# A change to a kernel

A Trainium2 kernel in raw Bass. Each change is traced through the code before it is run; then its result is given, and at the end why.

## The inputs

From the reference program:

~~~python
D_MODEL = 1024
BATCH = 1
SEQ = 512
DEPTH = 1
HEAD_DIM = 64
RWKV_HEADS = 8
RWKV_DIM = RWKV_HEADS * HEAD_DIM
LORA_W = 64
LORA_A = 64
LORA_G = 128
RWKV_COLS = 3 * RWKV_DIM + LORA_W + LORA_A + LORA_G
ATTN_PATTERNS = ((128, 1), (512, 4), (2048, 16))
ATTN_HEADS_PER_GROUP = 4
ATTN_HEADS = ATTN_HEADS_PER_GROUP * len(ATTN_PATTERNS)
ATTN_DIM = ATTN_HEADS * HEAD_DIM
ATTN_COLS = 3 * ATTN_DIM
ATTN_OUT_DIM = ATTN_HEADS_PER_GROUP * HEAD_DIM
ROT_DIM = HEAD_DIM // 4
ROPE_THETA = 500000.0
N_BRANCH = 2
IN_COLS = RWKV_COLS + ATTN_COLS + N_BRANCH * D_MODEL
MOE_GROUPS = 4
EXPERTS_PER_GROUP = 8
N_EXPERTS = MOE_GROUPS * EXPERTS_PER_GROUP
TOP_K_INNER = 2
D_EXPERT = D_MODEL // 2
MOE_BLOCK = 128
NORM_EPS = 1e-6
GN_EPS = 64e-5
DEPTH_2 = 2
CHUNK = 64
N_HEADS_A = 8
N_IDX_HEADS = 8
D_IDX = 64
TOPK_MAX = 256
Q_BLOCK = 128
N_HEADS_B = 8
N_PAST_CHUNKS = 8
BAND = (N_PAST_CHUNKS + 1) * CHUNK
REL_LO = -(CHUNK - 1)
REL_HI = 256
N_REL = REL_HI - REL_LO + 1
EPS = 1e-6
def setup_inputs(seed=0):
    out = dict(first_inputs(seed))
    for name, value in second_inputs(seed + 1).items():
        if name != "x":
            out[name + "_2"] = value
    return out
def setup_inputs(seed=0):
    import zlib
    import numpy as np
    out = dict(_drawn_inputs(seed))
    spreads = {}
    factors = {'gn_w': 2.832,
     'q_norm_g': 8.0,
     'k_norm_g': 8.0,
     'b_merge': 4.344,
     'b_router_group': 4.395,
     'b_router_expert': 3.527,
     'g_mix_2': 8.0,
     'b_in_2': 7.071,
     'qn_a_2': 8.0,
     'kn_a_2': 8.0,
     'qn_b_2': 8.0,
     'kn_b_2': 8.0,
     'rel_bias_2': 8.0,
     'g_ffn_2': 6.74}
    for name, (base, spread) in spreads.items():
        noise = np.random.default_rng([zlib.crc32(name.encode()), seed]).standard_normal(out[name].shape)
        drawn = base * np.exp(spread * noise) if base else spread * noise
        out[name] = jnp.asarray(drawn.astype(out[name].dtype))
    for name, factor in factors.items():
        out[name] = (out[name] * factor).astype(out[name].dtype)
    return out
~~~

## The kernel

This version passes the check below. Parts that the changes do not touch are left out, as marked.

~~~python
from contextlib import ExitStack
import numpy as np
import concourse.bass as bass
from concourse import mybir
F32 = mybir.dt.float32
I32 = mybir.dt.int32
ALU = mybir.AluOpType
ACT = mybir.ActivationFunctionType
AX = mybir.AxisListType.X
NEG = -1e30
SENT = -3e38
EPS = 1e-6
COLS = {}
_n = 0
for _name, _w in [("norm1", 8), ("mup", 14), ("mun", 14), ("wd0", 8), ("ag0", 8), ("kk", 4), ("ka", 4), ("rk", 4),
                  ("bm", 16), ("norm2", 8), ("c", 8),
                  ("bada0", 48), ("gmix0", 8), ("gffn0", 8), ("bg0", 16),
                  ("bada1", 48), ("gmix1", 8), ("gffn1", 8), ("bg1", 16)]:
    COLS[_name] = (_n, _w)
    _n += _w
NCOLS = _n
CONS = {}
_n = 0
for _name, _w in [("ident", 128), ("ones", 128), ("blk", 128), ("ist", 64), ("US", 64), ("LS", 64), ("UI", 64),
                  ("LI", 64), ("DU", 64), ("DL", 64), ("OU", 64), ("OL", 64), ("reset", 512), ("invf", 8),
                  ("chunk", 128), ("before", 128), ("tok", 4)]:
    CONS[_name] = (_n, _w)
    _n += _w
NCONS = _n
def constants():
    c = np.zeros((128, NCONS), np.float32)
    def put(name, v):
        o, w = CONS[name]
        c[:, o:o + w] = v
    p = np.arange(128)[:, None]
    q = np.arange(128)[None, :]
    put("ident", p == q)
    put("ones", 1.0)
    put("blk", (p // 64) == (q // 64))
    r = p % 64
    t = np.arange(64)[None, :]
    same = (r // 16) == (t // 16)
    put("ist", r == t)
    put("US", r < t)
    put("LS", r > t)
    put("UI", r <= t)
    put("LI", r >= t)
    put("DU", (r < t) & same)
    put("DL", (r > t) & same)
    put("OU", (r < t) & ~same)
    put("OL", (r > t) & ~same)
    put("reset", (np.arange(512)[None, :] % 64 != 0) * 1.0)
    half = np.arange(8, dtype=np.float32)
    put("invf", (np.float32(500000.0) ** (-(half * np.float32(2.0 / 16)))).astype(np.float32)[None, :])
    put("chunk", np.where((p < 64) & (q >= 64), NEG, 0.0))
    put("before", p < q)
    put("tok", p + 128 * np.arange(4)[None, :])
    rel = p - (np.arange(896)[None, :] - 384)
    a = np.abs(rel)
    m = [(a <= 64), (a <= 256) & (a % 4 == 0), (a <= 1024) & (a % 16 == 0)]
    toe = np.stack([np.where(x, 0.0, NEG) for x in m], 1).astype(np.float32).reshape(128, 3 * 896)
    return c, toe
class Sem:
    def __init__(self, handle, step):
        self.h, self.step, self.v = handle, step, 0
class Engine:
    def __init__(self, sem):
        self.sem, self.q, self.seen = sem, [], {}
def flat(deps):
    for d in deps:
        if d is None:
            continue
        if isinstance(d, list):
            yield from flat(d)
        else:
            yield d
def wait(eng, deps):
    for sem, v in flat(deps):
        if eng.seen.get(id(sem), 0) < v:
            eng.seen[id(sem)] = v
            eng.q.append(lambda e, s=sem, v=v: e.wait_ge(s.h, v) and None)
def op(eng, fn, *deps):
    wait(eng, deps)
    eng.sem.v += 1
    eng.q.append(lambda e: fn(e).then_inc(eng.sem.h, 1))
    return (eng.sem, eng.sem.v)
def program(nc, T, out, dbg=None):
    ctx = ExitStack()
    sem_n = [0]
    def newsem(step=1):
        sem_n[0] += 1
        return Sem(ctx.enter_context(nc.semaphore(f"s{sem_n[0]}")), step)
    PE, V, A, G, SP = (Engine(newsem()) for _ in range(5))
    TOP = 52000
    arena = ctx.enter_context(nc.sbuf_tensor("arena", [128, TOP], F32))
    psum = ctx.enter_context(nc.psum_tensor("psum", [128, 8, 512], F32))
    pos = [0]
    def al(*shape):
        n = int(np.prod(shape))
        a = arena[:, pos[0]:pos[0] + n]
        pos[0] += n
        assert pos[0] <= TOP, pos[0]
        if len(shape) == 2:
            a = a.rearrange("p (a b) -> p a b", a=shape[0])
        if len(shape) == 3:
            a = a.rearrange("p (a b c) -> p a b c", a=shape[0], b=shape[1])
        return a
    def v(fn, *deps):
        return op(V, fn, (V.sem, V.sem.v), *deps)
    def s(fn, *deps):
        return op(A, fn, (A.sem, A.sem.v), *deps)
    def mm(items, *deps):
        def fn(e):
            for o, l, r, a, b in items:
                i = e.matmul(o, l, r, start=a, stop=b)
            return i
        return op(PE, fn, *deps)
    def tp(items, *deps):
        def fn(e):
            for o, i_ in items:
                i = e.transpose(o, i_, ident)
            return i
        return op(PE, fn, *deps)
    def dma(eng, sem, o, i, *deps):
        wait(eng, deps)
        sem.v += 16
        eng.q.append(lambda e: e.dma_start(o, i).then_inc(sem.h, 16))
        return (sem, sem.v)
    def barrier():
        pts = [(x.sem, x.sem.v) for x in (PE, V, A, G)]
        for x in (PE, V, A, G):
            wait(x, pts)
    free = [None] * 8
    turn = [0]
    held = set()
    def bank():
        while turn[0] % 8 in held:
            turn[0] += 1
        i = turn[0] % 8
        turn[0] += 1
        return i, psum[:, i, :], free[i]
    NW = 3
    ring = al(NW, 4096)
    wsem = [newsem(16) for _ in range(NW)]
    wfree = [None] * NW
    wturn = [0]
    nring = [NW]
    def wload(src, nk, w):
        i = wturn[0] % nring[0]
        wturn[0] += 1
        view = ring[:, i, 0:nk * w].rearrange("p (k n) -> p k n", k=nk)
        t = dma(SP, wsem[i], view, src.rearrange("(k p) n -> p k n", p=128), wfree[i])
        return i, view, t
    cpool = [newsem(16) for _ in range(12)]
    cturn = [0]
    def small(o, i, *deps):
        dma(G, cpool[cturn[0]], o, i, *deps)
    def load_done():
        c = cpool[cturn[0]]
        cturn[0] = (cturn[0] + 1) % len(cpool)
        n = cpool[cturn[0]]
        wait(G, [(n, n.v)])
        return (c, c.v)
    def small1(o, i, *deps):
        small(o, i, *deps)
        return load_done()
    def tt(o, a, b, f, *deps):
        return v(lambda e: e.tensor_tensor(o, a, b, f), *deps)
    def ts(o, a, s1, s2, f1, f2=None, *deps):
        if f2 is None:
            return v(lambda e: e.tensor_scalar(o, a, s1, s2, f1), *deps)
        return v(lambda e: e.tensor_scalar(o, a, s1, s2, f1, f2), *deps)
    def stt(o, a, sc, b, f1, f2, *deps):
        return v(lambda e: e.scalar_tensor_tensor(out=o, in0=a, scalar=sc, in1=b, op0=f1, op1=f2), *deps)
    def act(o, a, f, *deps, **kw):
        return s(lambda e: e.activation(o, a, f, **kw), *deps)
    def red(o, a, f, *deps):
        return v(lambda e: e.tensor_reduce(o, a, AX, f), *deps)
    def cp(o, a, *deps):
        return v(lambda e: e.tensor_copy(o, a), *deps)
    def acp(o, a, *deps):
        return s(lambda e: e.activation(o, a, ACT.Copy), *deps)
    M, AD, SU, MX = ALU.mult, ALU.add, ALU.subtract, ALU.max
    con = al(NCONS)
    colb = al(NCOLS)
    X = al(4, 1024)
    hT = al(8, 512)
    small(con, T["con"])
    small(colb, T["cols"])
    small(X, T["x"][0].rearrange("(t p) d -> p t d", p=128))
    C0 = load_done()
    def K(name, lo=0, hi=None):
        o, w = CONS[name]
        return con[:, o + lo:o + (w if hi is None else hi)]
    def col(name, i):
        return colb[:, COLS[name][0] + i:COLS[name][0] + i + 1]
    ident = K("ident")
    cact = al(8)
    mods = al(96)
    arow = al(512)
    persistent = pos[0]
    def bc(a, n):
        return a.unsqueeze(1).to_broadcast([a.shape[0], n, a.shape[1]])
    def bci(a, w):
        return a.unsqueeze(2).to_broadcast([a.shape[0], a.shape[1], w])
    def rsqrt(o, a, scale, eps, *deps):
        ts(o, a, scale, eps, M, AD, *deps)
        act(o, o, ACT.Sqrt, (V.sem, V.sem.v))
        return v(lambda e: e.reciprocal(o, o), (A.sem, A.sem.v))
    def norm_T(scale, shift, *deps):
        m = pos[0]
        ss = al(4)
        rs = al(4)
        xn = al(4, 1024)
        for t in range(4):
            q = act(xn[:, t, :], X[:, t, :], ACT.Square, *deps, accum_out=ss[:, t:t + 1])
        q = rsqrt(rs, ss, 1.0 / 1024, EPS, q)
        for t in range(4):
            q = ts(xn[:, t, :], X[:, t, :], rs[:, t:t + 1], None, M, None, q)
        for k in range(8):
            i, b, f = bank()
            p = tp([(b[:, t * 128:(t + 1) * 128], xn[:, t, k * 128:(k + 1) * 128]) for t in range(4)], q, f, C0)
            if shift is None:
                free[i] = ts(hT[:, k, :], b, scale(k), None, M, None, p)
            else:
                free[i] = ts(hT[:, k, :], b, scale(k), shift(k), M, AD, p)
        pos[0] = m
        return (V.sem, V.sem.v)
    filler = [None]
    def work(n=1):
        for _ in range(n):
            if filler[0] is not None and next(filler[0], "end") == "end":
                filler[0] = None
    def gemm_T(src, w, evac, *deps):
        nk = src.shape[0] // 128
        sl, W, t = wload(src, nk, w)
        for cb in range(w // 128):
            i, b, f = bank()
            p = mm([(b, W[:, k, cb * 128:(cb + 1) * 128], hT[:, k, :], k == 0, k == nk - 1) for k in range(nk)],
                   t, f, *deps)
            free[i] = evac(cb, b, p)
        wfree[sl] = (PE.sem, PE.sem.v)
    def gemm_N(XT, src, w, evac, *deps, background=0):
        nk = src.shape[0] // 128
        sl, W, t = wload(src, nk, w)
        for tb in range(4):
            i, b, f = bank()
            p = mm([(b[:, 0:w], XT[:, k, tb * 128:(tb + 1) * 128], W[:, k, :], k == 0, k == nk - 1)
                    for k in range(nk)], t, f, *deps)
            free[i] = evac(tb, b[:, 0:w], p)
            work(background)
        wfree[sl] = (PE.sem, PE.sem.v)
    flip = [0]
    def evac_copy(o, b, p):
        flip[0] ^= 1
        return acp(o, b, p) if flip[0] else cp(o, b, p)
    def allpts():
        return [(V.sem, V.sem.v), (A.sem, A.sem.v)]
    def rope_tables(posi):
        cs = al(4, 8)
        sn = al(4, 8)
        m = pos[0]
        pf = al(4)
        ang = al(4, 8)
        k = al(4, 8)
        pi_ = al(4).bitcast(I32)
        small(pi_, posi)
        cp(pf, pi_, load_done())
        tt(ang, bci(pf, 8), bc(K("invf"), 4), M, C0)
        for o, off in ((sn, 0.0), (cs, 1.0)):
            ts(k, ang, float(np.float32(1 / (2 * np.pi))), 12582912.0, M, AD)
            ts(k, k, 12582912.0, None, SU)
            c1 = 6.28125
            c2 = float(np.float32(np.round((2 * np.pi - c1) * 2 ** 20) / 2 ** 20))
            c3 = float(np.float32(2 * np.pi - c1 - c2))
            stt(o, k, -c1, ang, M, AD)
            stt(o, k, -c2, o, M, AD)
            stt(o, k, -c3, o, M, AD)
            if off:
                ts(o, o, float(np.pi / 2), None, AD)
                ts(k, o, float(np.pi), float(-2 * np.pi), ALU.is_gt, M)
                tt(o, o, k, AD)
            ts(o, o, 3.1415925, -3.1415925, ALU.min, MX)
            act(o, o, ACT.Sin, (V.sem, V.sem.v))
            wait(V, [(A.sem, A.sem.v)])
        pos[0] = m
        return cs, sn
    def head_norm(Z, H, g):
# ... lines 289 to 291 left out
        for t in range(4):
            tt(sq, Z[:, t, :], Z[:, t, :], M)
            red(ss[:, t, :], sq.rearrange("p (h d) -> p h d", d=64), AD)
        rsqrt(ss, ss, 1.0 / 64, EPS)
        for t in range(4):
            z = Z[:, t, :].rearrange("p (h d) -> p h d", d=64)
            tt(z, z, bci(ss[:, t, :], 64), M)
            tt(z, z, bc(g, H), M)
        pos[0] = m
    def head_rope(Z, H, cs, sn):
        m = pos[0]
        a, b, c, d = (al(H, 8) for _ in range(4))
        for t in range(4):
            z = Z[:, t, :].rearrange("p (h d) -> p h d", d=64)
            t1, t2 = z[:, :, 0:8], z[:, :, 8:16]
            co, si = bc(cs[:, t, :], H), bc(sn[:, t, :], H)
            tt(a, t1, co, M)
            tt(b, t2, si, M)
            tt(c, t2, co, M)
            tt(d, t1, si, M)
            tt(t1, a, b, SU)
            tt(t2, c, d, AD)
        pos[0] = m
    def transpose_heads(Z, n, OT, *deps):
        for j in range(n):
            i, b, f = bank()
            p = tp([(b[:, t * 128:(t + 1) * 128], Z[:, t, j * 128:(j + 1) * 128]) for t in range(4)], f, C0, *deps)
            free[i] = evac_copy(OT[:, j, :], b, p)
    def transpose_pad(Z, n, OT, *deps):
        z = op(G, lambda e: e.memset(OT, 0.0), *deps)
        for j in range(n):
            i, b, f = bank()
            p = tp([(b[:, t * 128:(t + 1) * 128], Z[:, t, j * 128:(j + 1) * 128]) for t in range(4)], f, C0, *deps)
            q1 = acp(OT[0:64, 2 * j, :], b[0:64, :], p, z)
            q2 = cp(OT[64:128, 2 * j + 1, :], b[64:128, :], p, z)
            free[i] = [q1, q2]
        return [q1, q2]
    def attention(jobs, wmax, *deps):
        m = pos[0]
        NS, NP = 3, 2
        S = al(NS, wmax)
        PT = al(NP, wmax)
        nm = al(NS, 1)
        l = al(NS, 1)
        n_ = len(jobs)
# ... lines 337 to 367 left out
        def out_(n):
            pieces, o, half = jobs[n]
            up = n % NP
            vs = [x for pc in pieces for x in pc[3]]
            nv = len(vs)
            i, b, f = bank()
            p = mm([(b[half, 0:128], vs[j], PT[:, up, j * 128:(j + 1) * 128], j == 0, j == nv - 1)
                    for j in range(nv)], f, ptd[n])
            pv[up] = p
            free[i] = evac_copy(o, b[half, 0:128], p)
# ... lines 378 to 384 left out
        pos[0] = m
    D = dbg or {}
    def tap(name, ap, dst):
        if name in D:
            small(D[name] if dst is None else dst(D[name]), ap, (PE.sem, PE.sem.v), allpts())
            done = load_done()
            for x in (PE, V, A, G):
                wait(x, [done])
    h1 = norm_T(lambda k: col("norm1", k), None, C0)
    cc_ = colb[:, COLS["c"][0]:COLS["c"][0] + 8]
# ... lines 395 to 418 left out
        free[i_m] = cp(mods, bm[:, 0:96], rfree)
# ... lines 420 to 423 left out
    US = al(14, 512)
    m_raw = pos[0]
    U = al(14, 514)
# ... lines 427 to 443 left out
    pos[0] = m_raw
# ... lines 445 to 457 left out
    LD = load_done()
# ... lines 459 to 464 left out
    hp = [slice(0, 64), slice(64, 128)]
    def c3(a):
        return a.rearrange("p (c t) -> p c t", t=64)
    def each(o, l, r, *deps):
        items = []
        for c in range(8):
            cc = slice(c * 64, c * 64 + 64)
            for h in hp:
                rr = r[h, cc] if r.shape[1] == 512 else r[h, :]
                items.append((o[h, cc], l[h, cc], rr, True, True))
        return mm(items, *deps)
    nring[0] = 2
# ... lines 477 to 480 left out
    def prepare(pr, d, kk, t1, Vn, kds, vn_done, out):
        rT, kT = US[:, pr, :], US[:, 4 + pr, :]
        R, W1T, U1, MrbT, MrkT, Bn, Kn, e1 = out
# ... lines 484 to 490 left out
        free[i] = q
# ... lines 492 to 494 left out
        free[i] = q
# ... lines 496 to 502 left out
        q1 = act(e3, cum, ACT.Exp, scale=-1.0)
# ... lines 504 to 527 left out
        US_, UI_, DU_, DL_, OU_ = ("US", "UI", "DU", "DL", "OU") if d == 0 else ("LS", "LI", "DL", "DU", "OL")
        def masked(o, l, r, name):
            i, b, f = bank()
            p = each(b, l, r, f, ready)
            free[i] = tt(c3(o), c3(b), bc(K(name), 8), M, p)
            return i, b, p
# ... lines 534 to 542 left out
        last = free[i] = tt(c3(Lt), c3(b), bc(K(OU_), 8), M, p)
        yield
        R0 = lw
        last = tt(c3(R0), c3(Dt), bc(ist, 8), AD)
        def prod(o, l, r, add=None, *deps):
            nonlocal last
            i, b, f = bank()
            p = each(b, l, r, f, last, *deps)
            if add is None:
                last = free[i] = cp(o, b, p)
            else:
                last = free[i] = tt(o, b, add, AD, p)
# ... lines 555 to 562 left out
    for pr in range(4):
# ... lines 564 to 575 left out
        free[i] = q
# ... lines 577 to 581 left out
        free[i] = vn_done = acp(Vn, b, p)
        G_ = [[al(512) for _ in range(8)] for _ in range(2)]
# ... lines 584 to 589 left out
        pos[0] = m_d
        bon = al(8)
        Y = al(512)
# ... lines 593 to 596 left out
        free[i] = cp(bon, b[:, 0:8], p)
        yb = []
        for d in range(2):
            i, b, f = bank()
            held.add(i)
            yb.append((i, b))
            wait(PE, [f])
        st = [al(2, 64) for _ in range(2)]
        sp_ = [al(64) for _ in range(2)]
        SA = [al(64) for _ in range(2)]
# ... lines 607 to 650 left out
        red(mean, c3(Y), AD)
        ts(mean, mean, 1.0 / 64, None, M)
        tt(c3(Y), c3(Y), bci(mean, 64), SU)
        tt(t1, Y, Y, M)
        q = red(var, c3(t1), AD)
        rsqrt(var, var, 1.0 / 64, 64e-5, q)
        tt(c3(Y), c3(Y), bci(var, 64), M)
        tt(c3(Y), c3(Y), bc(gnw[:, pr, :], 8), M)
        tt(c3(Y), c3(Y), bc(gnb[:, pr, :], 8), AD)
        tt(c3(t1), c3(Vn), bci(bon, 64), M)
        tt(Y, Y, t1, AD)
        i, b, f = bank()
        p = mm([(b[hp[h], c * 64:c * 64 + 64], US[:, 13, c * 64:c * 64 + 64],
                 gup[:, (2 * pr + h) * 64:(2 * pr + h) * 64 + 64], True, True)
                for c in range(8) for h in range(2)], f)
        free[i] = q = tt(Y, Y, b, M, p)
        i, b, f = bank()
        p = each(b, Y, ist, f, q)
        free[i] = cp(yT[:, pr, :], b, p)
        pos[0] = m_pr
    work(1000)
    barrier()
    nring[0] = NW
    wfree[2] = [allpts(), (PE.sem, PE.sem.v)]
    pos[0] = m_rwkv
    small(X, T["x"][0].rearrange("(t p) d -> p t d", p=128))
    xload = load_done()
    tap("yrT", yT, None)
    oT = al(2, 512)
    m_at = pos[0]
# ... lines 681 to 684 left out
    Z = al(4, 1536)
    gq = al(64)
    gk = al(64)
    small(gq, T["q_norm_g"].to_broadcast([128, 64]))
    small(gk, T["k_norm_g"].to_broadcast([128, 64]))
    cs, sn = rope_tables(T["pos1"])
    for n in range(5):
        w = 512 if n < 4 else 256
        def ev(tb, b, p, n=n, w=w):
            if n < 3:
                return evac_copy(Z[:, tb, n * 512:n * 512 + w], b, p)
            return evac_copy(Zv[:, tb, (n - 3) * 512:(n - 3) * 512 + w], b, p)
        gemm_N(hT, w_in[:, 1792 + n * 512:1792 + n * 512 + w], w, ev, h1)
    wait(V, [(A.sem, A.sem.v)])
    for Zh, g in ((Z[:, :, 0:768], gq), (Z[:, :, 768:1536], gk)):
        head_norm(Zh, 12, g)
        head_rope(Zh, 12, cs, sn)
        if g is gq:
            transpose_pad(Zh, 6, qT, (V.sem, V.sem.v))
        else:
            transpose_heads(Zh, 6, kT, (V.sem, V.sem.v))
    barrier()
    pos[0] = m_z
    toe = al(3, 896)
    small(toe, T["toe"].rearrange("p (a b) -> p a b", a=3))
    TL = load_done()
    jobs = []
    for hh in range(4):
        for tb in range(4):
            pieces = []
            qs = None
            for g in range(3):
                hd = g * 4 + hh
                hs = hp[hd % 2]
                lo, hi = (max(tb - 1, 0), min(tb + 2, 4)) if g == 0 else (0, 4)
                def fill(S, b, pt, g=g, tb=tb, lo=lo, hi=hi):
                    off = lo * 128 - 128 * tb + 384
                    return stt(S, b, 0.125, toe[:, g, off:off + (hi - lo) * 128], M, AD, pt, TL)
                pieces.append((qT[:, hd, tb * 128:(tb + 1) * 128], kT[:, hd // 2, lo * 128:hi * 128], fill,
                               [Zv[:, c, hd * 64:hd * 64 + 64] for c in range(lo, hi)]))
            hs = hp[hh % 2]
            jobs.append((pieces, oT[hs, hh // 2, tb * 128:(tb + 1) * 128], hs))
    attention(jobs, 1408)
    barrier()
    pos[0] = m_at
    tap("oT", oT, None)
    def merge(XTa, wa, ga, ba, XTb, wb, gb, bb, wo, post):
        m = pos[0]
        mT = al(8, 512)
        g = al(2, 512)
        na, nb = wa.shape[0] // 128, wb.shape[0] // 128
        for half in range(4):
            cw = slice(half * 256, half * 256 + 256)
            slg, Wg, tg = wload_multi([(ga[:, cw], 8), (gb[:, cw], 8)], 256)
            slw, Ww, tw = wload_multi([(wa[:, cw], na), (wb[:, cw], nb)], 256)
            for cb in range(2):
                d = half * 2 + cb
                cs_ = slice(cb * 128, cb * 128 + 128)
                for n in range(2):
                    i, b, f = bank()
                    p = mm([(b, Wg[n][:, k, cs_], hT[:, k, :], k == 0, k == 7) for k in range(8)], tg, f)
                    q = act(g[:, n, :], b, ACT.Sigmoid, p, (V.sem, V.sem.v), bias=(ba, bb)[n](d))
                    free[i] = q
                    XT, nk = ((XTa, na), (XTb, nb))[n]
                    i, b, f = bank()
                    p = mm([(b, Ww[n][:, k, cs_], XT[:, k, :], k == 0, k == nk - 1) for k in range(nk)], tw, f)
                    if n == 0:
                        free[i] = tt(mT[:, d, :], g[:, 0, :], b, M, p, q)
                    else:
                        free[i] = tt(g[:, 1, :], g[:, 1, :], b, M, p, q)
                        tt(mT[:, d, :], mT[:, d, :], g[:, 1, :], AD)
            wfree[slg] = wfree[slw] = (PE.sem, PE.sem.v)
        q = (V.sem, V.sem.v)
        for n in range(2):
            gemm_N(mT, wo[:, n * 512:(n + 1) * 512], 512, lambda tb, b, p, n=n: post(tb, n, b, p), q)
        barrier()
        pos[0] = m
    def wload_multi(parts, w):
        i = wturn[0] % nring[0]
        wturn[0] += 1
        views, at = [], 0
        for src, nk in parts:
            view = ring[:, i, at:at + nk * w].rearrange("p (k n) -> p k n", k=nk)
            t = dma(SP, wsem[i], view, src.rearrange("(k p) n -> p k n", p=128), wfree[i])
            views.append(view)
            at += nk * w
        return i, views, t
    def add_x(tb, n, b, p):
        xs = X[:, tb, n * 512:(n + 1) * 512]
        return tt(xs, xs, b, AD, p, xload)
    merge(yT, T["w_rwkv_out"][0], w_in[:, 4096:5120], lambda d: col("bm", d),
          oT, T["w_attn_out"][0], w_in[:, 5120:6144], lambda d: col("bm", 8 + d), T["w_out"][0], add_x)
    tap("x1", X, lambda t: t.rearrange("(t p) d -> p t d", p=128))
    pos[0] = persistent
    h2 = norm_T(lambda k: col("norm2", k), None, allpts())
    gate = al(4, 32)
    m_moe = pos[0]
    wr = al(8, 36)
    br = al(36)
    small(wr, T["w_router"].rearrange("(k p) n -> p k n", p=128), h2)
    small(br, T["b_router"].to_broadcast([128, 36]), h2)
    RL = load_done()
    lg = al(4, 36)
    i, b, f = bank()
    p = mm([(b[:, tb * 36:tb * 36 + 36], hT[:, k, tb * 128:(tb + 1) * 128], wr[:, k, :], k == 0, k == 7)
            for tb in range(4) for k in range(8)], f, RL, h2)
    free[i] = tt(lg, b[:, 0:144].rearrange("p (a b) -> p a b", a=4), bc(br, 4), AD, p)
    gl, el = lg[:, :, 0:4], lg[:, :, 4:36]
    mxg = al(4)
    oh = al(4, 4)
    idx = al(4, 4)
    tmp = al(4, 4)
    pg = al(4)
    red(mxg, gl, MX)
    tt(oh, gl, bci(mxg, 4), ALU.is_equal)
    def first(o, n, w, mx, ix):
        tt(n, o, bc(ix, 4), M)
        red(mx, n, MX)
        tt(n, n, bci(mx, w), ALU.is_equal)
        tt(o, o, n, M)
    ix32 = al(32)
    mx1 = al(4)
    mx2 = al(4)
    fm = al(4)
    for j in range(32):
        v(lambda e, j=j: e.memset(ix32[:, j:j + 1], float(32 - j)))
    first(oh, idx, 4, fm, ix32[:, 0:4])
    tt(tmp, gl, bci(mxg, 4), SU)
    q = (V.sem, V.sem.v)
    q = act(tmp, tmp, ACT.Exp, q)
    wait(V, [q])
    red(pg, tmp, AD)
    v(lambda e: e.reciprocal(pg, pg))
    e1 = al(4, 32)
    o1 = al(4, 32)
    o2 = al(4, 32)
    t32 = al(4, 32)
    inv = al(4, 4)
    ts(inv, oh, -1.0, -NEG, AD, M)
    for t in range(4):
        ev4 = e1[:, t, :].rearrange("p (g e) -> p g e", g=4)
        tt(ev4, el[:, t, :].rearrange("p (g e) -> p g e", g=4), bci(oh[:, t, :], 8), M)
        tt(ev4, ev4, bci(inv[:, t, :], 8), AD)
    red(mx1, e1, MX)
    tt(o1, e1, bci(mx1, 32), ALU.is_equal)
    first(o1, t32, 32, fm, ix32)
    stt(e1, o1, 3 * NEG, e1, M, AD)
    red(mx2, e1, MX)
    tt(o2, e1, bci(mx2, 32), ALU.is_equal)
    first(o2, t32, 32, fm, ix32)
    p1 = al(4)
    p2 = al(4)
    q = tt(p2, mx2, mx1, SU)
    q = act(p2, p2, ACT.Exp, q)
    ts(p1, p2, 1.0, None, AD, None, q)
    v(lambda e: e.reciprocal(p1, p1))
    tt(p1, p1, pg, M)
    tt(p2, p2, p1, M)
    tt(o1, o1, bci(p1, 32), M)
    tt(o2, o2, bci(p2, 32), M)
    tt(gate, o1, o2, AD)
    barrier()
    pos[0] = m_moe
    tap("gate", gate, None)
    def ffn_up(aT, n0, Wg, Wu, nb, g, tg, tu, read):
        for j in range(nb):
            js = slice(j * 128, j * 128 + 128)
            ig, bg, fg = bank()
            pg_ = mm([(bg, Wg[:, k, js], hT[:, k, :], k == 0, k == 7) for k in range(8)], tg, fg)
            iu, bu, fu = bank()
            pu_ = mm([(bu, Wu[:, k, js], hT[:, k, :], k == 0, k == 7) for k in range(8)], tu, fu)
            gg = g[:, j % 2, :]
            q = act(gg, bg, ACT.Sigmoid, pg_, silu_free[j % 2])
            free[ig] = tt(gg, gg, bg, M, q)
            free[iu] = tt(aT[:, n0 + j, :], gg, bu, M, pu_, read)
            silu_free[j % 2] = free[iu]
    silu_free = [None, None]
    aT = al(2, 4, 512)
    gs = al(2, 512)
    ard = [None, None]
    for e_ in range(32):
        sg, Wg, tg = wload(T["w_gate"][0, e_], 8, 512)
        su, Wu, tu = wload(T["w_up"][0, e_], 8, 512)
        u = e_ % 2
        ffn_up(aT[:, u], 0, Wg, Wu, 4, gs, tg, tu, ard[u])
        wfree[sg] = wfree[su] = (PE.sem, PE.sem.v)
        q = (V.sem, V.sem.v)
        sd, Wd, td = wload(T["w_down"][0, e_], 4, 1024)
        for tb in range(4):
            for n in range(2):
                i, b, f = bank()
                p = mm([(b, aT[:, u, k, tb * 128:(tb + 1) * 128], Wd[:, k, n * 512:(n + 1) * 512], k == 0, k == 3)
                        for k in range(4)], td, f, q)
                xs = X[:, tb, n * 512:(n + 1) * 512]
                free[i] = stt(xs, b, gate[:, tb, e_:e_ + 1], xs, M, AD, p)
        ard[u] = p
        wfree[sd] = p
    barrier()
    pos[0] = persistent
    tap("x2", X, lambda t: t.rearrange("(t p) d -> p t d", p=128))
    cs, sn = rope_tables(T["pos2"])
    m_l = pos[0]
    for L in range(2):
        pos[0] = m_l
        mod = al(48)
        bo = COLS[f"bada{L}"][0]
        tt(mod, mods[:, L * 48:L * 48 + 48], colb[:, bo:bo + 48], AD)
        scm = al(8)
        scf = al(8)
        for o, at, g in ((scm, 8, "gmix"), (scf, 32, "gffn")):
            go = COLS[f"{g}{L}"][0]
            ts(o, mod[:, at:at + 8], 1.0, None, AD)
            tt(o, o, colb[:, go:go + 8], M)
        hq = norm_T(lambda k: scm[:, k:k + 1], lambda k: mod[:, k:k + 1], allpts())
        w2 = T["w_in_2"][L]
        qiT = al(8, 512)
# ... lines 901 to 915 left out
        gn = al(4, 64)
        for n, nm_ in enumerate(("qn_a_2", "kn_a_2", "qn_b_2", "kn_b_2")):
            small(gn[:, n, :], T[nm_][L:L + 1].to_broadcast([128, 64]), hq)
        load_done()
        ks = al(4, 128)
        chunk = K("chunk")
        sc_ = al(3, 512)
        r_ = al(2, 512)
        m8 = al(8)
        def selection():
            rfree = [None, None]
            rr = 0
            v(lambda e: e.tensor_copy(sel[:, 0, 0:128], chunk))
            for tb in range(1, 4):
                w = (tb + 1) * 128
                acc = sc_[:, tb - 1, 0:w]
                for h in range(8):
                    i, b, f = bank()
                    p = mm([(b[:, 0:w], qiT[:, h, tb * 128:(tb + 1) * 128], kiT[:, 0:w], True, True)], f, ki_done)
                    u = rr % 2
                    rr += 1
                    free[i] = q = act(r_[:, u, 0:w], b[:, 0:w], ACT.Relu, p, rfree[u])
                    wc = wi[:, tb, h:h + 1]
                    if h == 0:
                        rfree[u] = ts(acc, r_[:, u, 0:w], wc, None, M, None, q)
                    else:
                        rfree[u] = stt(acc, r_[:, u, 0:w], wc, acc, M, AD, q)
                    if h % 2:
                        yield
                tt(acc[:, w - 128:w], acc[:, w - 128:w], chunk, AD)
                for _ in range(16):
                    v(lambda e, acc=acc: e.max(m8, acc))
                    v(lambda e, acc=acc: e.match_replace(acc, m8, acc, SENT))
                    yield
                ts(sel[:, tb, 0:w], acc, -2e38, NEG, ALU.is_gt, M)
                yield
        def project(c0, w, dst, background=0):
            bt = small1(br_[:, 0:w], T["b_in_2"][L:L + 1, c0:c0 + w].to_broadcast([128, w]), (V.sem, V.sem.v))
            own = (PE.sem, PE.sem.v)
            def ev(tb, b, p):
                q = tt(dst(tb), b, br_[:, 0:w], AD, p, bt, own, (A.sem, A.sem.v))
                return q
            gemm_N(hT, w2[:, c0:c0 + w], w, ev, hq, background=background)
        def two(Zs, OT):
            for h in range(2):
                q = v(lambda e, h=h: e.tensor_copy(Zk[:, :, 64 * h:64 * h + 64], Zs), (PE.sem, PE.sem.v))
            transpose_heads(Zk, 1, OT.unsqueeze(1), q)
        def done():
            return (V.sem, V.sem.v)
# ... lines 965 to 968 left out
        head_rope(ks[:, :, 0:64], 1, cs, sn)
        ts(wi, ks[:, :, 64:72], float(64 ** -0.5 * 8 ** -0.5), None, M)
        two(ks[:, :, 0:64], kiT)
        ki_done = allpts()
        filler[0] = selection()
        project(0, 512, lambda tb: Zq[:, tb, :], 4)
# ... lines 975 to 977 left out
        project(512, 128, lambda tb: ks[:, tb, :], 1)
        cp(va, ks[:, :, 64:128])
        head_norm(ks[:, :, 0:64], 1, gn[:, 1, :])
        head_rope(ks[:, :, 0:64], 1, cs, sn)
# ... lines 982 to 989 left out
        work(1000)
        barrier()
        pos[0] = m_b
        bias = al(2, 512)
        bt = [None, None]
        bfree = [None, None]
        def load_bias(h):
            bt[h % 2] = small1(bias[:, h % 2, :], T["relb"][L, h], bfree[h % 2])
        load_bias(0)
        load_bias(1)
# ... lines 1000 to 1004 left out
                def fa(S, b, pt, tb=tb, w=w):
                    return stt(S, b, 0.125, sel[:, tb, 0:w], M, AD, pt)
                def fb(S, b, pt, tb=tb, w=w, h=h):
                    if tb == 1 and 1 <= h < 7:
                        load_bias(h + 1)
                    q = stt(S, b, 0.125, bias[:, h % 2, 512 - w:512], M, AD, pt, bt[h % 2])
                    bfree[h % 2] = q
                    tt(S[:, w - 128:w], S[:, w - 128:w], chunk, AD)
                    return q
# ... lines 1014 to 1020 left out
        pos[0] = m_a
        gt = al(2, 1024)
        dg = al(128)
        for n, at in ((0, 16), (1, 40)):
# ... lines 1025 to 1032 left out
        def add_gated(n_):
            def post(tb, n, b, p):
                q = tt(gx, b, gt[:, n_, n * 512:(n + 1) * 512], M, p)
                xs = X[:, tb, n * 512:(n + 1) * 512]
                tt(xs, xs, gx, AD)
                return q
            return post
# ... lines 1040 to 1043 left out
        gs = al(2, 512)
        silu_free[0] = silu_free[1] = None
        for n in range(6):
# ... lines 1047 to 1049 left out
            if n == 0:
                wait(PE, [hq])
            ffn_up(aT2, n * 4, Wg, Wu, w // 128, gs, tg, tu, None)
            wfree[sg] = wfree[su] = (PE.sem, PE.sem.v)
# ... lines 1054 to 1070 left out
    od = dma(G, osem, out[0].rearrange("(t p) d -> p t d", p=128), X, allpts())
    wait(G, [od])
    with ctx:
        block = ctx.enter_context(nc.Block())
        for eng, deco in ((PE, block.tensor), (V, block.vector), (A, block.scalar), (G, block.gpsimd),
                          (SP, block.sync)):
            @deco
            def _(e, eng=eng):
                for fn in eng.q:
                    fn(e)
def kernel(**inputs):
# ... lines 1082 to 1084 left out
    def cols(x):
        return x.reshape(-1, 128).T
# ... lines 1087 to 1108 left out
    T = {k: nc.dram_tensor(f"in_{k}", x.shape, mybir.dt.from_np(x.dtype), kind="ExternalInput").ap()
         for k, x in arrays.items()}
    out = nc.dram_tensor("out_x", (1, 512, 1024), F32, kind="ExternalOutput").ap()
    dbg = {k: nc.dram_tensor(f"dbg_{k}", sh, F32, kind="ExternalOutput").ap() for k, sh in DBG.items()}
# ... lines 1113 to 1115 left out
DBG = {}
~~~

## The check

Each version is built for the chip and then run in the instruction-level simulator with its race detector on. The run must end, and the outputs must be finite and agree with the reference within bounds. A version can fail by a data race, a semaphore race, a deadlock, NaN or inf, wrong values, a read of memory that it has not written, or a refusal by the build. The simulator fills memory that was never written with NaN and refuses most reads of bytes that still belong to an earlier tile. The race detector takes semaphore waits and drains, with what follows from them, as order. Queue order serves between TensorE's matmuls and transposes, except in the row-tile case below; on another engine it does not order a compute instruction's write after an earlier compute instruction's read, whatever the distance. It also counts as data races, when nothing orders them, two engines on one PSUM bank and 32-partition quadrant, reads included; two matmuls from different row tiles of one tiling mode into one bank and quadrant; and two Pool instructions in which different Q7 cores both read or both write the same 16 partitions, the cores being counted from each operand's start partition. A wait on an engine's compute instruction covers its earlier compute instructions. Most reads of SBUF or PSUM bytes last written under another tensor's name are refused, padding included.

## Change 1, to the kernel above

~~~diff
--- before.py
+++ after.py
@@ -9,6 +9,8 @@
 AX = mybir.AxisListType.X
 NEG = -1e30
 SENT = -3e38
+SLOTS = 64
+LIMIT = SLOTS
 EPS = 1e-6
 COLS = {}
 _n = 0
@@ -23,7 +25,7 @@
 _n = 0
 for _name, _w in [("ident", 128), ("ones", 128), ("blk", 128), ("ist", 64), ("US", 64), ("LS", 64), ("UI", 64),
                   ("LI", 64), ("DU", 64), ("DL", 64), ("OU", 64), ("OL", 64), ("reset", 512), ("invf", 8),
-                  ("chunk", 128), ("before", 128), ("tok", 4)]:
+                  ("chunk", 128), ("before", 128), ("tok", 4), ("iota", 64)]:
     CONS[_name] = (_n, _w)
     _n += _w
 NCONS = _n
@@ -54,6 +56,7 @@
     put("invf", (np.float32(500000.0) ** (-(half * np.float32(2.0 / 16)))).astype(np.float32)[None, :])
     put("chunk", np.where((p < 64) & (q >= 64), NEG, 0.0))
     put("before", p < q)
+    put("iota", np.arange(64)[None, :])
     put("tok", p + 128 * np.arange(4)[None, :])
     rel = p - (np.arange(896)[None, :] - 384)
     a = np.abs(rel)
@@ -82,7 +85,7 @@
 def op(eng, fn, *deps):
     wait(eng, deps)
     eng.sem.v += 1
-    eng.q.append(lambda e: fn(e).then_inc(eng.sem.h, 1))
+    eng.q.append(lambda e, sem=eng.sem: fn(e).then_inc(sem.h, 1))
     return (eng.sem, eng.sem.v)
 def program(nc, T, out, dbg=None):
     ctx = ExitStack()
@@ -141,6 +144,7 @@
         return i, psum[:, i, :], free[i]
     NW = 3
     ring = al(NW, 4096)
+    slots = [ring[:, n, :] for n in range(NW)]
     wsem = [newsem(16) for _ in range(NW)]
     wfree = [None] * NW
     wturn = [0]
@@ -148,7 +152,7 @@
     def wload(src, nk, w):
         i = wturn[0] % nring[0]
         wturn[0] += 1
-        view = ring[:, i, 0:nk * w].rearrange("p (k n) -> p k n", k=nk)
+        view = slots[i][:, 0:nk * w].rearrange("p (k n) -> p k n", k=nk)
         t = dma(SP, wsem[i], view, src.rearrange("(k p) n -> p k n", p=128), wfree[i])
         return i, view, t
     cpool = [newsem(16) for _ in range(12)]
@@ -198,6 +202,7 @@
     cact = al(8)
     mods = al(96)
     arow = al(512)
+    flag = al(1).bitcast(I32)
     persistent = pos[0]
     def bc(a, n):
         return a.unsqueeze(1).to_broadcast([a.shape[0], n, a.shape[1]])
@@ -207,11 +212,12 @@
         ts(o, a, scale, eps, M, AD, *deps)
         act(o, o, ACT.Sqrt, (V.sem, V.sem.v))
         return v(lambda e: e.reciprocal(o, o), (A.sem, A.sem.v))
-    def norm_T(scale, shift, *deps):
+    def norm_T(scale, shift, *deps, save=None):
         m = pos[0]
+        xn = al(4, 1024)
+        m_x = pos[0]
         ss = al(4)
         rs = al(4)
-        xn = al(4, 1024)
         for t in range(4):
             q = act(xn[:, t, :], X[:, t, :], ACT.Square, *deps, accum_out=ss[:, t:t + 1])
         q = rsqrt(rs, ss, 1.0 / 1024, EPS, q)
@@ -224,6 +230,9 @@
                 free[i] = ts(hT[:, k, :], b, scale(k), None, M, None, p)
             else:
                 free[i] = ts(hT[:, k, :], b, scale(k), shift(k), M, AD, p)
+        if save is not None:
+            pos[0] = m_x
+            return (V.sem, V.sem.v), small1(save.rearrange("(t p) d -> p t d", p=128), xn, q)
         pos[0] = m
         return (V.sem, V.sem.v)
     filler = [None]
@@ -764,7 +773,7 @@
         wturn[0] += 1
         views, at = [], 0
         for src, nk in parts:
-            view = ring[:, i, at:at + nk * w].rearrange("p (k n) -> p k n", k=nk)
+            view = slots[i][:, at:at + nk * w].rearrange("p (k n) -> p k n", k=nk)
             t = dma(SP, wsem[i], view, src.rearrange("(k p) n -> p k n", p=128), wfree[i])
             views.append(view)
             at += nk * w
@@ -776,9 +785,14 @@
           oT, T["w_attn_out"][0], w_in[:, 5120:6144], lambda d: col("bm", 8 + d), T["w_out"][0], add_x)
     tap("x1", X, lambda t: t.rearrange("(t p) d -> p t d", p=128))
     pos[0] = persistent
-    h2 = norm_T(lambda k: col("norm2", k), None, allpts())
-    gate = al(4, 32)
+    rows = nc.dram_tensor("h_rows", [512, 1024], F32).ap()
+    yrows = nc.dram_tensor("y_rows", [32 * SLOTS, 1024], F32).ap()
+    gk = al(2, 4)
+    over = al(4, 32)
+    crow = al(8).bitcast(I32).rearrange("p (a b) -> p a b", a=2)
+    srow = al(16).bitcast(I32)
     m_moe = pos[0]
+    h2, saved = norm_T(lambda k: col("norm2", k), None, allpts(), save=rows)
     wr = al(8, 36)
     br = al(36)
     small(wr, T["w_router"].rearrange("(k p) n -> p k n", p=128), h2)
@@ -806,14 +820,11 @@
     mx1 = al(4)
     mx2 = al(4)
     fm = al(4)
-    for j in range(32):
-        v(lambda e, j=j: e.memset(ix32[:, j:j + 1], float(32 - j)))
+    ts(ix32, K("iota", 0, 32), -1.0, 32.0, M, AD)
     first(oh, idx, 4, fm, ix32[:, 0:4])
-    tt(tmp, gl, bci(mxg, 4), SU)
-    q = (V.sem, V.sem.v)
+    q = tt(tmp, gl, bci(mxg, 4), SU)
     q = act(tmp, tmp, ACT.Exp, q)
-    wait(V, [q])
-    red(pg, tmp, AD)
+    red(pg, tmp, AD, q)
     v(lambda e: e.reciprocal(pg, pg))
     e1 = al(4, 32)
     o1 = al(4, 32)
@@ -840,12 +851,165 @@
     v(lambda e: e.reciprocal(p1, p1))
     tt(p1, p1, pg, M)
     tt(p2, p2, p1, M)
+    ohs = al(4, 32)
+    rank = al(4, 32)
+    under = al(4, 32)
+    base = al(32)
+    t2_ = al(4, 32)
+    q = tt(ohs, o1, o2, AD)
+    i, b, f = bank()
+    p = mm([(b[:, tb * 32:tb * 32 + 32], K("before") if t == tb else K("ones"), ohs[:, t, :], t == 0, t == tb)
+            for tb in range(4) for t in range(tb + 1)], f, q)
+    free[i] = cp(rank, b[:, 0:128].rearrange("p (a b) -> p a b", a=4), p)
+    ts(under, rank, float(LIMIT), None, ALU.is_lt)
+    ts(base, ix32, -float(SLOTS), 32.0 * SLOTS, M, AD)
+    tt(t2_, rank, bc(base, 4), AD)
+    vk = al(4)
+    pk = al(4)
+    for n, (o, pn) in enumerate(((o1, p1), (o2, p2))):
+        tt(t32, o, under, M)
+        red(vk, t32, AD)
+        tt(t32, t32, t2_, M)
+        red(pk, t32, AD)
+        cp(crow[:, n, :], pk)
+        tt(gk[:, n, :], pn, vk, M)
     tt(o1, o1, bci(p1, 32), M)
     tt(o2, o2, bci(p2, 32), M)
-    tt(gate, o1, o2, AD)
+    tt(over, o1, o2, AD)
+    ts(under, under, -1.0, 1.0, M, AD)
+    tt(over, over, under, M)
+    tt(t32, ohs, under, M)
+    fl = al(1)
+    q = red(fl, t32.rearrange("p a b -> p (a b)"), AD)
+    i, b, f = bank()
+    p = mm([(b[:, 0:1], K("ones"), fl, True, True)], f, q)
+    free[i] = flagged = cp(flag, b[:, 0:1], p)
+    Sel = al(4, 32 * SLOTS)
+    tt(rank, rank, ohs, M)
+    ts(ohs, ohs, -1.0, 1e4, AD, M)
+    tt(rank, rank, ohs, AD)
+    for tb in range(4):
+        q = tt(Sel[:, tb, :].rearrange("p (e c) -> p e c", e=32), bc(K("iota"), 32), bci(rank[:, tb, :], SLOTS),
+               ALU.is_equal)
+    i, b, f = bank()
+    p = mm([(b[:, j:j + 1], Sel[:, tb, j * 128:(j + 1) * 128], K("tok")[:, tb:tb + 1], tb == 0, tb == 3)
+            for j in range(16) for tb in range(4)], f, q)
+    free[i] = cp(srow, b[:, 0:16], p)
+    routed = (V.sem, V.sem.v)
     barrier()
     pos[0] = m_moe
-    tap("gate", gate, None)
+    XT = al(2, 8, 128)
+    gg = al(2, 512)
+    aa = al(2, 512)
+    aT = al(2, 4, 128)
+    NX = 5
+    extra = al(NX, 4096)
+    hflat = hT.rearrange("p a b -> p (a b)")
+    Gt = [hflat[:, n * 1024:(n + 1) * 1024] for n in range(2)]
+    Yt = [hflat[:, 2048 + n * 1024:3072 + n * 1024] for n in range(2)]
+    slots += [extra[:, n, :] for n in range(NX)]
+    wsem += [newsem(16) for _ in range(NX)]
+    wfree += [[(PE.sem, PE.sem.v), allpts(), saved]] * NX
+    nring[0] = NW + NX
+    gsem = [newsem(16) for _ in range(2)]
+    ysem = [newsem(16) for _ in range(2)]
+    gfree = [None, None]
+    yfree = [None, None]
+    n2 = colb[:, COLS["norm2"][0]:COLS["norm2"][0] + 8]
+    def gather(sem, o, src, ix, *deps):
+        wait(G, deps)
+        sem.v += 16
+        G.q.append(lambda e: e.indirect_dma_start(out=o, out_offset=None, in_=src,
+                                                  in_offset=bass.IndirectOffsetOnAxis(ap=ix, axis=0))
+                   .then_inc(sem.h, 16))
+        return (sem, sem.v)
+    xt_done = [None] * 16
+    a_done = [None] * 16
+    wts = {}
+    def expert_in(j):
+        u = j % 2
+        g = gather(gsem[u], Gt[u], rows, srow[:, j:j + 1], gfree[u], saved, routed)
+        for half in range(2):
+            i, b, f = bank()
+            p = tp([(b[:, n * 128:(n + 1) * 128], Gt[u][:, (4 * half + n) * 128:(4 * half + n + 1) * 128])
+                    for n in range(4)], f, g)
+            free[i] = tt(XT[:, u, 4 * half:4 * half + 4, :], b.rearrange("p (a b) -> p a b", a=4),
+                         bci(n2[:, 4 * half:4 * half + 4], 128), M, p)
+        gfree[u] = p
+        xt_done[j] = free[i]
+    def expert_up(j):
+        u = j % 2
+        wts[j] = [wload(T[nm][0, 2 * j + n], nk, w) for nm, nk, w in (("w_gate", 8, 512), ("w_up", 8, 512),
+                                                                      ("w_down", 4, 1024)) for n in range(2)]
+        bs = []
+        for n in range(2):
+            i, b, f = bank()
+            w2_ = wts[j][2 * n:2 * n + 2]
+            p = mm([(b[hp[h], :], XT[:, u, k, hp[h]], w2_[h][1][:, k, :], k == 0, k == 7)
+                    for k in range(8) for h in range(2)], f, xt_done[j], w2_[0][2], w2_[1][2])
+            for h in range(2):
+                wfree[w2_[h][0]] = p
+            bs.append((i, b, p))
+        q = act(gg[:, u, :], bs[0][1], ACT.Sigmoid, bs[0][2], a_done[j - 2] if j > 1 else None)
+        free[bs[0][0]] = tt(gg[:, u, :], gg[:, u, :], bs[0][1], M, q)
+        free[bs[1][0]] = q = tt(aa[:, u, :], gg[:, u, :], bs[1][1], M, bs[1][2])
+        a_done[j] = q
+    def expert_down(j):
+        u = j % 2
+        i, b, f = bank()
+        p = tp([(b[:, n * 128:(n + 1) * 128], aa[:, u, n * 128:(n + 1) * 128]) for n in range(4)], f, a_done[j])
+        free[i] = q = acp(aT[:, u], b.rearrange("p (a b) -> p a b", a=4), p)
+        wd = wts[j][4:6]
+        i0, b0, f0 = bank()
+        i1, b1, f1 = bank()
+        p = mm([(bb[hp[h], :], aT[:, u, k, hp[h]], wd[h][1][:, k, n * 512:(n + 1) * 512], k == 0, k == 3)
+                for k in range(4) for n, bb in ((0, b0), (1, b1)) for h in range(2)], f0, f1, q, wd[0][2], wd[1][2])
+        for h in range(2):
+            wfree[wd[h][0]] = p
+        free[i0] = q0 = cp(Yt[u][:, 0:512], b0, p, yfree[u])
+        free[i1] = q1 = acp(Yt[u][:, 512:1024], b1, p, yfree[u])
+        yfree[u] = dma(A, ysem[u], yrows[j * 128:(j + 1) * 128, :], Yt[u], q0, q1)
+    expert_in(0)
+    for j in range(17):
+        if j < 16:
+            expert_up(j)
+        if j < 15:
+            expert_in(j + 1)
+        if j:
+            expert_down(j - 1)
+    last = (PE.sem, PE.sem.v)
+    csem = newsem(16)
+    for n in range(2):
+        for tb in range(4):
+            R = extra[:, n, tb * 1024:(tb + 1) * 1024]
+            csem = newsem(16)
+            g = gather(csem, R, yrows, crow[:, n, tb:tb + 1], yfree[0], yfree[1], last)
+            stt(X[:, tb, :], R, gk[:, n, tb:tb + 1], X[:, tb, :], M, AD, g)
+    nring[0] = NW
+    barrier()
+    engines = (PE, V, A, G, SP)
+    before = ([x.sem for x in engines], [dict(x.seen) for x in engines], list(free), list(wfree), list(wsem))
+    entry = [(x.sem, x.sem.v) for x in engines]
+    for x in engines:
+        wait(x, [flagged] + (entry[0:4] if x is SP else []))
+        x.sem = newsem()
+        def enter(e, x=x):
+            x.cond = e.If(e.value_load(flag[0:1, 0:1], min_val=0, max_val=1024) > 0)
+            x.cond.__enter__()
+        x.q.append(enter)
+    for n in range(NW):
+        wsem[n] = newsem(16)
+        wfree[n] = None
+    bsem = newsem(16)
+    xn = extra.rearrange("p a b -> p (a b)")[:, 0:4096].rearrange("p (a b) -> p a b", a=4)
+    aF = extra.rearrange("p a b -> p (a b)")[:, 4096:8192].rearrange("p (u a b) -> p u a b", u=2, a=4)
+    gs = extra.rearrange("p a b -> p (a b)")[:, 8192:9216].rearrange("p (a b) -> p a b", a=2)
+    g = dma(G, bsem, xn, rows.rearrange("(t p) d -> p t d", p=128))
+    for k in range(8):
+        i, b, f = bank()
+        p = tp([(b[:, t * 128:(t + 1) * 128], xn[:, t, k * 128:(k + 1) * 128]) for t in range(4)], g, f)
+        free[i] = ts(hT[:, k, :], b, col("norm2", k), None, M, None, p)
+    h_all = free[i]
     def ffn_up(aT, n0, Wg, Wu, nb, g, tg, tu, read):
         for j in range(nb):
             js = slice(j * 128, j * 128 + 128)
@@ -859,27 +1023,32 @@
             free[iu] = tt(aT[:, n0 + j, :], gg, bu, M, pu_, read)
             silu_free[j % 2] = free[iu]
     silu_free = [None, None]
-    aT = al(2, 4, 512)
-    gs = al(2, 512)
+    wait(PE, [h_all])
     ard = [None, None]
     for e_ in range(32):
         sg, Wg, tg = wload(T["w_gate"][0, e_], 8, 512)
         su, Wu, tu = wload(T["w_up"][0, e_], 8, 512)
         u = e_ % 2
-        ffn_up(aT[:, u], 0, Wg, Wu, 4, gs, tg, tu, ard[u])
+        ffn_up(aF[:, u], 0, Wg, Wu, 4, gs, tg, tu, ard[u])
         wfree[sg] = wfree[su] = (PE.sem, PE.sem.v)
         q = (V.sem, V.sem.v)
         sd, Wd, td = wload(T["w_down"][0, e_], 4, 1024)
         for tb in range(4):
             for n in range(2):
                 i, b, f = bank()
-                p = mm([(b, aT[:, u, k, tb * 128:(tb + 1) * 128], Wd[:, k, n * 512:(n + 1) * 512], k == 0, k == 3)
+                p = mm([(b, aF[:, u, k, tb * 128:(tb + 1) * 128], Wd[:, k, n * 512:(n + 1) * 512], k == 0, k == 3)
                         for k in range(4)], td, f, q)
                 xs = X[:, tb, n * 512:(n + 1) * 512]
-                free[i] = stt(xs, b, gate[:, tb, e_:e_ + 1], xs, M, AD, p)
+                free[i] = stt(xs, b, over[:, tb, e_:e_ + 1], xs, M, AD, p)
         ard[u] = p
         wfree[sd] = p
-    barrier()
+    ends = [(x.sem, x.sem.v) for x in (PE, V, A)]
+    for x in engines:
+        wait(x, ends)
+        x.q.append(lambda e, x=x: x.cond.__exit__(None, None, None) and None)
+    for x, sem, seen in zip(engines, before[0], before[1]):
+        x.sem, x.seen = sem, seen
+    free[:], wfree[:], wsem[:] = before[2], before[3], before[4]
     pos[0] = persistent
     tap("x2", X, lambda t: t.rearrange("(t p) d -> p t d", p=128))
     cs, sn = rope_tables(T["pos2"])
~~~

### Trace

1. The diff in order.
- Constants `SLOTS`, `LIMIT` = 64 and an `iota` block of 64 columns.
- `op` binds `sem=eng.sem`; `slots` is a Python list of ring views, used in `wload` and `wload_multi`.
- `flag`, one int32 word, joins the persistent area.
- `norm_T` puts `xn` first and can save it to DRAM.
- New DRAM tensors `h_rows` [512,1024] and `y_rows` [2048,1024]; new tiles `gk`, `over`, `crow`, `srow`.
- `ix32` comes from `iota`. New routing: `rank`, `under`, `base`, `Sel`, `flag`, `srow`.
- The expert loop over 32 experts becomes 16 pairs over gathered tokens, with 8 weight slots, `gsem`, `ysem` and PSUM halves.
- A gather-combine with `csem`, then the old dense loop inside an `If` with fresh semaphores, then restored state.

2. Space. Constants: 1740 + 64 = 1804. Persistent: 12288 + 1804 + 256 + 8192 + 8 + 96 + 512 + 1 = 23157. `m_moe` = 23157 + 8 + 128 + 8 + 16 = 23317. The expert phase adds 2048 + 1024 + 1024 + 1024 + 20480 = 25600, giving 48917 words against 52000. Outside the routing and expert phases growth is 65 words, and left-out allocations prevent a total.

3. `norm_T` with `save`. Does anything overwrite `xn` while the DMA reads it? `pos[0] = m_x` keeps the 4096 words, so `wr` and later tiles lie above. The save waits `q`, the last scaling. XT, `gg` and `aa` later reuse exactly those words. `gather(... saved, routed)` puts `saved` in front of the first gather; PE waits `g`, V's XT write waits PE, and A's `gg` write waits a matmul that waited `xt_done`. The chain covers all three tiles.

4. Rank. lhsT `before` is p<q, so output row q counts the chosen tokens before it; earlier blocks use `ones`. Groups tb=0..3 have 1, 2, 3, 4 matmuls, run one after another in one bank. A later group's start clears bits over the whole bank, but finished groups receive no further add, so their data stay, which agrees with the Trainium skill's PSUM page. The same holds for the 16 groups of `srow`.

5. Indices. `ix32` = 32 - j, as before. `base` = -64(32 - j) + 2048 = 64j, so expert 0 gets 0 and expert 31 gets 1984. `crow` = 64e + rank, at most 2047. A dropped choice gives index 0 and weight 0 through `vk`. The copies to int32 start from exact integers. `gk` uses the final `p1`, `p2`, and the raw `o1`, `o2` are read before scaling.

6. `Sel`. `ohs` becomes 0 or -1e4, so an unchosen expert has rank -1e4 and matches no iota value; rank 64 or more matches none either. Shapes are [128,32,64] on both inputs. Column j*128+m sums token numbers into `srow[m, j]`. An empty slot gives 0, hence token 0, which is finite and a valid row. Every row of `y_rows` is later written: 16 × 128 = 2048.

7. Gathers. `Gt` uses hT words 0..2047, `Yt` words 2048..4095. The router matmul reads hT before the barrier, so both are free. For j=0 and 1 the two gathers use `gsem[0]` and `gsem[1]`; j=2 waits `gfree[0]`, PE's transposes, which waited value 16. Each semaphore therefore has one DMA in flight up to 128.

8. Weight slots. Load L goes to a slot last used by L-8. Is `wfree` already the right point? For expert pair j the loads 6j..6j+5 reuse 6j-8..6j-3. Load 6j-8 is `w_down` of pair j-2, whose `expert_down` is emitted in iteration j-1; load 6j-3 is `w_up` of pair j-1, emitted earlier. For j=2: loads 12..17 reuse 4..9, all consumed in code already emitted. No old point is used and no cycle appears. The start offset of `wturn` only rotates the slots. New slots start with PE, V, A and `saved` points, enough for Sel and router tiles. For the last pair (loads 90..95) the same rule holds.

9. Paired matmuls. Outputs `b[hp[h], :]` are partitions 0..63 and 64..127: different quadrants with separate bits, so interleaved groups do not clear one another. K=128 for both, so no different row tiles appear. Gate and up use separate banks; V reads gate after A via `q`, and `free` is V's point.

10. Buffer reuse, j=2 against j=0. `gg[0]` waits `a_done[0]`. `aa[0]`'s reader, the transpose in `expert_down(0)`, precedes up(2)'s matmuls on PE, and V waits those. `aT[0]` is written after PE's later transpose. XT[0] for j=2 is written after up(0) on PE. `Yt[0]` is rewritten only after `yfree[0]`, waited by both V and A.

11. Output rows. ACT stores pair j at rows 128j, equal to 64·(2j); the lower half is expert 2j. The gathers wait both final `yfree` values, each 8 × 16 = 128, with serial DMAs per semaphore. R occupies extra slots 0 and 1, eight disjoint blocks, after `last`. Each R has its own `csem`, and `stt` waits it. X is ordered by V's own wait.

12. The `If`. Can a skipped branch leave someone waiting? Inside, `x.sem = newsem()`, new `wsem` and `bsem` take all increments; afterwards the old sems, `seen`, `free`, `wfree`, `wsem` return. So neither path changes an outer count. `op` now binds the semaphore at emission, which is necessary because queues run later. Value-0 waits are skipped, but the barrier includes each compute engine's own semaphore, and SP waits the entry points.

13. Branch taken. `xn` lies in extra slot 0, `aF` in slot 1, `gs` in slot 2: 9216 of 20480 words. Their old readers are behind the barrier. hT is rebuilt from `rows` times `norm2`, the same value as before. V's hT writes follow Yt's stores through `yfree` → gather → `g` → `stt`. Each engine ends by waiting PE, V and A; every SP load and `g` was consumed by PE. Kept choices are excluded by `over`, dropped choices by `gk`, so none counts twice.

14. Names and ranges. `gk` and `gs` are rebound, but earlier queue entries captured argument values. `flag` comes from a sum at most 1024, matching `max_val`; its writer is `flagged`, waited by every engine. The old `gate` has no printed reader left. The Trainium skill does not say how an engine's register load or conditional is built; printed lines show no conflict.

15. Weighing. No fault follows from the printed lines. The riskiest access is the combine gather of `yrows`, closed by its `yfree[0], yfree[1], last` waits; next is the conditional, closed by the separate semaphores and `ends`. Remaining doubt concerns the builder's handling of the `If` and space in hidden phases. The forecast is a pass.

Verdict before the run: it passes the check (chance of passing: 80 in 100).

### Result

The version passed the check.

## Why change 1 passed

A near version failed with a data race:

~~~text
RaceCondition: Single-core race (core 0)
WRITE(arena) without proper synchronization with prior op READ(arena) which is SP_sequencer instruction #156, but this WRITE is only synchronized with SP_sequencer instructions through #153.
Prior Instruction I-26474 :  SP TensorLoad wait:S[s4]>=1 out=[R[SP_tmp_load_arena_26473]] in=[dt.int32@arena_set+23316:[[52000, 1], [1, 1]]] 
Current Instruction I-24357 : ACT Activation wait:S[s2]>=1060 out=[dt.float32@arena_set+23284:[[52000, 128], [1, 1024]], dt.float32@arena_set+27380:[[52000, 128], [1, 1]]] in=[dt.float32@arena_set+14348:[[52000, 128], [1, 1024]], 0, 1, 0] func=ActivationFunctionType.Square  update:S[s3]++1
~~~

From that version to this one:

~~~diff
--- before.py
+++ after.py
@@ -203,4 +203,5 @@
     mods = al(96)
     arow = al(512)
+    flag = al(1).bitcast(I32)
     persistent = pos[0]
     def bc(a, n):
@@ -791,5 +792,4 @@
     crow = al(8).bitcast(I32).rearrange("p (a b) -> p a b", a=2)
     srow = al(16).bitcast(I32)
-    flag = al(1).bitcast(I32)
     m_moe = pos[0]
     h2, saved = norm_T(lambda k: col("norm2", k), None, allpts(), save=rows)
~~~

The place most easily broken is the lifetime of `flag`. Each of the five engines reads it at run time through `e.value_load(flag[0:1, 0:1], ...)`. SP's read carries no increment of its own: `barrier()` stands before the reads and so covers no engine's read, and the waits on `ends` lie inside the `If` and are skipped with it. A later write to that word is therefore ordered after SP's read only if its engine has come to wait, directly or through another engine, on a DMA that SP issued after the read.

In this version `flag = al(1).bitcast(I32)` stands before `persistent = pos[0]`. Every later `pos[0] = persistent` starts above the word (23156), and no printed line writes it after `flagged`.

The near version allocated it just before `m_moe`, at 23156 + 8 + 128 + 8 + 16 = 23316, the address in I-26474, `SP TensorLoad`. After the `If`, `pos[0] = persistent` releases it. `cs`, `sn`, `mod`, `scm` and `scf` take 128 words, so `xn` in the layer's `norm_T` starts at 23284. The Square I-24357 writes 23284 to 24307, over the flag. It waits only `S[s2]>=1060`, and the checker finds it ordered with SP only through #153, not #156.

The rule is the checker's, as in the message: a write needs order after an earlier read on another sequencer. The skill's overview likewise says engines run in parallel and synchronize only through semaphores. A chip run of the near version: not run.

The trace in hindsight. The forecast was right. Step 12, with step 14, carried the forecast on the conditional: fresh semaphores inside, saved ones outside, and `flagged` waited by every engine. Both looked only at the write before the read. Neither asked who may overwrite `flag` after SP's unsignalled read, so the line that matters, the placement before `persistent`, was counted in step 2 (23157) but never given as a reason. Its total agrees with the message: without the flag `persistent` is 23156, and `X` at 14348 matches the Square's input. The pass settles, for the simulator, step 15's doubts about how the `If` builds and about space in hidden phases. The pass by itself does not show whether the overflow branch ran.

To carry over. When a change makes every engine load a branch flag from SBUF, check who may reuse that word after the slowest reader. If an engine's load signals nothing and no barrier after the load covers it, the word must lie where no later allocation reaches, or its reuse by another engine must wait on something that engine signals after the load.
